# A change to a kernel

A Trainium2 kernel in raw Bass. Each change is traced through the code before it is run; then its result is given, and at the end why.

## The inputs

From the reference program:

~~~python
D_MODEL = 1024
BATCH = 1
SEQ = 1024
DEPTH = 1
DEC_BATCH = 8
DEC_SEQ = 8
PAST_LEN = 8192
PAGE_SIZE = 128
RET_HEADS = 8
RET_DK = 64
RET_DV = D_MODEL // RET_HEADS
RET_CHUNK = 128
ROPE_BASE = 10000.0
LRU_WIDTH = D_MODEL
LRU_BLOCKS = 16
LRU_BW = LRU_WIDTH // LRU_BLOCKS
CONV_W = 4
LRU_C = 8.0
PEER_HEADS = 8
PEER_NKEYS = 128
PEER_N = PEER_NKEYS * PEER_NKEYS
PEER_DKEY = 256
PEER_HALF = PEER_DKEY // 2
PEER_TOPK = 16
PEER_BLOCK = 128
Q_W = RET_HEADS * RET_DK
V_W = RET_HEADS * RET_DV
IN_WIDTH = 2 * Q_W + 2 * V_W + 2 * LRU_WIDTH + 2 * D_MODEL
EPS = 1e-6
kernel_name = "hybrid_retention_rglru_peer_adaln_step"
F32 = jnp.float32
_drawn_inputs = setup_inputs
def setup_inputs(seed: int = 0) -> dict:
    key = jax.random.key(seed)
    ks = jax.random.split(key, 32)
    nrm = lambda k, shape, s: jax.random.normal(k, shape, F32) * s
    gain = lambda k, shape: 1.0 + 0.05 * jax.random.normal(k, shape, F32)
    a0 = jax.random.uniform(ks[17], (DEPTH, LRU_WIDTH), F32, minval=0.9, maxval=0.999)
    return {
        "x_prompt": nrm(ks[0], (BATCH, SEQ, D_MODEL), 1.0),
        "x_sample": nrm(ks[1], (DEC_BATCH, DEC_SEQ, D_MODEL), 1.0),
        "c_prompt": nrm(ks[2], (BATCH, D_MODEL), 1.0),
        "c_sample": nrm(ks[3], (DEC_BATCH, D_MODEL), 1.0),
        "state_ret": nrm(ks[4], (DEPTH, DEC_BATCH, RET_HEADS, RET_DK, RET_DV), 0.5),
        "state_lru": nrm(ks[5], (DEPTH, DEC_BATCH, LRU_WIDTH), 0.5),
        "state_conv": nrm(ks[6], (DEPTH, DEC_BATCH, CONV_W - 1, LRU_WIDTH), 1.0),
        "w_ada": nrm(ks[7], (DEPTH, D_MODEL, 6 * D_MODEL), 0.5 * D_MODEL ** -0.5),
        "b_ada": nrm(ks[8], (DEPTH, 6 * D_MODEL), 0.01),
        "norm1_w": gain(ks[9], (DEPTH, D_MODEL)),
        "w_in": nrm(ks[10], (DEPTH, D_MODEL, IN_WIDTH), D_MODEL ** -0.5),
        "ret_gn_w": gain(ks[11], (DEPTH, V_W)),
        "conv_w": nrm(ks[12], (DEPTH, CONV_W, LRU_WIDTH), CONV_W ** -0.5),
        "conv_b": nrm(ks[13], (DEPTH, LRU_WIDTH), 0.01),
        "lru_wa": nrm(ks[14], (DEPTH, LRU_BLOCKS, LRU_BW, LRU_BW), LRU_BW ** -0.5),
        "lru_ba": nrm(ks[15], (DEPTH, LRU_WIDTH), 0.01),
        "lru_wx": nrm(ks[16], (DEPTH, LRU_BLOCKS, LRU_BW, LRU_BW), LRU_BW ** -0.5),
        "lru_bx": nrm(ks[18], (DEPTH, LRU_WIDTH), 0.01),
        "lru_lambda": jnp.log(a0) - jnp.log1p(-a0),
        "w_out": nrm(ks[19], (DEPTH, D_MODEL, D_MODEL), D_MODEL ** -0.5),
        "norm2_w": gain(ks[20], (DEPTH, D_MODEL)),
        "peer_wq": nrm(ks[21], (DEPTH, D_MODEL, PEER_HEADS * PEER_DKEY), D_MODEL ** -0.5),
        "peer_k1": nrm(ks[22], (DEPTH, PEER_NKEYS, PEER_HALF), PEER_HALF ** -0.5),
        "peer_k2": nrm(ks[23], (DEPTH, PEER_NKEYS, PEER_HALF), PEER_HALF ** -0.5),
        "peer_u": nrm(ks[24], (DEPTH, PEER_N, D_MODEL), D_MODEL ** -0.5),
        "peer_v": nrm(ks[25], (DEPTH, PEER_N, D_MODEL), 1.0),
        "final_norm_w": gain(ks[26], (D_MODEL,)),
    }
def setup_inputs(seed=0):
    import zlib
    import numpy as np
    out = dict(_drawn_inputs(seed))
    spreads = {}
    factors = {'ret_gn_w': 3.738, 'lru_ba': 24.815, 'lru_bx': 8.0}
    for name, (base, spread) in spreads.items():
        noise = np.random.default_rng([zlib.crc32(name.encode()), seed]).standard_normal(out[name].shape)
        drawn = base * np.exp(spread * noise) if base else spread * noise
        out[name] = __import__('jax').numpy.asarray(drawn.astype(out[name].dtype))
    for name, factor in factors.items():
        out[name] = (out[name] * factor).astype(out[name].dtype)
    return out
~~~

## The kernel

This version passes the check below. Parts that the changes do not touch are left out, as marked.

~~~python
import math
from contextlib import ExitStack
import numpy as np
import concourse.bass as bass
from concourse import mybir
F32 = mybir.dt.float32
U32 = mybir.dt.uint32
BF16 = mybir.dt.bfloat16
ALU = mybir.AluOpType
ACT = mybir.ActivationFunctionType
AX = mybir.AxisListType.X
P = 128
D = 1024
KC = D // P
SEQ = 1024
NB, NS = 8, 8
TS = NB * NS
T = SEQ + TS
NT = SEQ // P + 1
TPAD = NT * P
H = 8
DK = 64
CONV = 4
HIST = CONV - 1
FIRST = 2 * P
LATER = SEQ - FIRST
TA = FIRST + TS
CW = DK + DK + P
TOPK = 16
NKEY = 128
EPS = 1e-6
PAST = 8192
CUT = LATER // 2
BANK = 512
STAIRS = ((0, 1, 16, 0), (1, 1, 8, 16), (2, 2, 5, 24), (4, 4, 3, 34), (8, 8, 1, 46))
NCAND = 54
ID_STEP = 2 * NKEY * NKEY
ADA_W = 512
ADA_CH = ADA_W // P
COLS = 4
ROWS = 32 * (COLS - 1) + 1 + NB
NSLAB = 6 * D // ADA_W
EARLY = (2, 3, 0, 1)
NMOD = 6 * KC
SH1, SC1, G1, SH2, SC2, G2 = 0, 8, 16, 24, 32, 40
V_N1, V_N2, V_GN, V_CB, V_CW, V_BA, V_BX, V_LAM, V_FN, NVEC = 0, 1, 2, 3, 4, 8, 9, 10, 11, 12
LOW = -3.0e38
GT = 2 * P
NGRP = SEQ // GT
SG = 0
XG = ((0, GT + TS), (GT + TS, GT), (2 * GT + TS, GT), (3 * GT + TS, GT))
PW = 2 * NKEY
HK = NKEY // 2
VB, SB, VD = 4, 4, 6
QB = P // SB
TURN_AT = 8
EB = 4
NSU = H // 2
NUNIT = NGRP * H + NSU
NDG = NGRP - 1
SAMPLE = NT - 1
NPIECE = 16
LOW_K = 3
LINKS = 13
TKU = 17
FIRST_Q, LAST_Q = -2, 4 * NDG - 3
TILES = (0, SAMPLE) + tuple(range(1, NT - 1))
SLOTS = 14
ORDER = (0, 1, 8, 2, 3, 4, 5, 6, 7)
def width(t):
    return TS if t == SAMPLE else P
def job_starts():
    at, dot0, sum0 = 0, {}, {}
    for t in TILES:
        dot0[t] = at
        at += width(t)
        if t == 1:
            sum0[SAMPLE] = at
            at += width(SAMPLE)
    for t in (NT - 3, NT - 2):
        sum0[t] = at
# ... lines 82 to 88 stand in the diff
HALF_B, END_B = 160, 350
def on_pe(n):
    return n >= PE_FROM and (n - SUM6) % 3 == 2
def pe_jobs(lo, hi):
    return [n for n in range(lo, hi) if on_pe(n)]
def pe_before(n):
    return len(pe_jobs(PE_FROM, n))
def row_slot(n):
    return n % VD if n < WIDE else (n - WIDE) % VW
def row_uses():
    last, uses = {}, []
    for n in range(NJOB):
        before = last.get(row_slot(n))
        uses.append((1 if before is None else uses[before][0] + 1, before))
        last[row_slot(n)] = n
    return uses
ROW_USES = row_uses()
def stages():
# ... lines 107 to 115 stand in the diff
    return rows
def steps(row):
    _, n0, n1, m0, m1, count = row
    first, pieces = int(m0 * NPIECE), int((m1 - m0) * NPIECE)
    for j in range(count):
        yield (range(first + pieces * j // count, first + pieces * (j + 1) // count),
               range(n0 + (n1 - n0) * j // count, n0 + (n1 - n0) * (j + 1) // count))
def placed():
    done, read = [], []
    for row in stages():
        for pieces, cols in steps(row):
            for x in pieces:
                if x % NPIECE == NPIECE - 1:
                    done.append(cols.start)
                if x % NPIECE == 9:
                    read.append(cols.start)
    return done, read
def tables():
    t = np.zeros((TPAD,), np.float32)
    t[:SEQ] = np.arange(SEQ)
    t[SEQ:T] = PAST + np.arange(TS) % NS
    half = DK // 2
    inv = np.power(np.float32(10000.0), -np.arange(half, dtype=np.float32) / np.float32(half)).astype(np.float32)
    ang = (t[:, None] * inv[None]).astype(np.float32).astype(np.float64)
    cos, sin = np.cos(ang), np.sin(ang)
    rope_c = np.concatenate([cos, cos], 1).reshape(NT, P, DK)[list(ORDER)].transpose(1, 0, 2)
    rope_s = np.concatenate([-sin, sin], 1).reshape(NT, P, DK)[list(ORDER)].transpose(1, 0, 2)
    lg = np.log1p(-np.exp2(-5.0 - np.arange(H)))
    n = np.arange(P)
    diff = n[None, :] - n[:, None]
    mask = np.where(diff[None] >= 0, np.exp(np.maximum(diff, 0)[None] * lg[:, None, None]), 0.0)
    m = np.arange(TS)
    sdiff = m[None, :] - m[:, None]
    same = (m[None, :] // NS == m[:, None] // NS) & (sdiff >= 0)
    smask = np.where(same[None], np.exp(np.maximum(sdiff, 0)[None] * lg[:, None, None]), 0.0)
    xi = np.exp((n[None, :] + 1.0) * lg[:, None])
    scale = DK ** -0.5
    zeta = np.exp((P - 1.0 - n[:, None]) * lg[None]) * scale
    szeta = np.exp((NS - 1.0 - (m % NS)[:, None, None]) * lg[None, :, None]) * scale
    szeta = szeta * (m[:, None, None] // NS == np.arange(NB)[None, None, :])
    gch = np.stack([np.exp(P * lg), np.exp(NS * lg)])
    place = np.stack([np.arange(TOPK), np.arange(TOPK)])
    for i0, ni, nj, p0 in STAIRS:
        place[0, i0:i0 + ni] = p0 + nj * np.arange(ni)
    place = place * ID_STEP
    c = {
        "rope_c": rope_c, "rope_s": rope_s,
        "dmask": mask.transpose(1, 0, 2), "smask": smask.transpose(1, 0, 2),
        "xi": np.broadcast_to(xi[None], (DK, H, P)),
        "zeta": zeta, "szeta": szeta,
        "gch": np.broadcast_to(gch[None], (P, 2, H)),
        "ident": np.eye(P),
        "iota": np.broadcast_to(np.arange(P)[None], (P, P)),
        "place": np.broadcast_to(place[None], (P, 2, TOPK)),
    }
    return {k: np.ascontiguousarray(v, dtype=np.float32) for k, v in c.items()}
class Half:
    def __init__(self, sample):
        self.sample = sample
        self.base = 0 if sample else H
        self.n = FIRST if sample else LATER
        self.nt = self.n // P
        self.cols = TA if sample else LATER
        self.tiles = self.nt + 1 if sample else self.nt
        self.rope0 = 0 if sample else FIRST // P + 1
        self.quads = ((0, 2),) if sample else ((0, 4), (4, 6))
        self.low, self.high = ((0, 2), (2, 3)) if sample else self.quads
        self.slices = ((0, TA),) if sample else ((0, CUT), (CUT, LATER))
        self.nst, self.nvar = (10, 1) if sample else (10, 2)
        self.st0, self.sf0, self.sd0 = (0, 0, 0) if sample else (11 * H, 10 * H, H)
        self.so0, self.so = (0, 32) if sample else (32 * H, 16)
        self.lead = 0 if sample else 1
class Chain:
    def __init__(self, eng, sem):
        self.eng, self.sem, self.base, self.k, self.off = eng, sem, 0, 0, None
    def __call__(self, ins):
        self.k += 1
        ins.then_inc(self.sem, 1)
        at = self.base + self.k
        self.eng.wait_ge(self.sem, at if self.off is None else self.off + at)
# ... lines 196 to 198 left out
    def end(self, n):
# ... lines 200 to 203 left out
def program(nc, I, O, S):
# ... lines 205 to 221 left out
    with ctx:
# ... lines 223 to 232 left out
        W = sb(ctx, "W", [P, NKEY, GT])
# ... lines 234 to 241 left out
        bump, top = [0], [NKEY * GT]
# ... lines 243 to 255 left out
        vbuf = sb(ctx, "vbuf", [P, VB, D])
# ... lines 257 to 269 left out
        iota4 = sb(ctx, "iota4", [P, NKEY, 2], BF16)
        oh2 = sb(ctx, "oh2", [P, 2, SB, NKEY], BF16)
# ... lines 272 to 294 left out
        bump[0] = NKEY * GT - 3520
        top_wo = bump[0]
        rope_c, rope_s = early_tile([P, NT, DK]), early_tile([P, NT, DK])
# ... lines 298 to 505 left out
        def half_tiles(z):
# ... lines 507 to 524 left out
            else:
                assert bump[0] <= top_wo - 2 * NKEY
# ... lines 527 to 544 left out
        keys = carve(flat, top_wo - 2 * NKEY, [P, 2, NKEY])
        assert 9 * D + 2 * XW + after_wo <= top_wo - 2 * NKEY
# ... lines 547 to 1061 left out
        with nc.Block() as block:
# ... lines 1063 to 1091 left out
            def _(v):
# ... lines 1093 to 1108 left out
                dl_.end(H)
# ... lines 1110 to 1123 left out
        acc = {SAMPLE: htok[:, 0, :], NT - 3: htok[:, 1, :], NT - 2: htok[:, 0, :]}
# ... lines 1125 to 1137 left out
        sum_bank = {NT - 3: scat, NT - 2: [vflat[:, i * BANK:(i + 1) * BANK] for i in range(2)]}
# ... lines 1139 to 1144 left out
        h_in, v_in = [sem("h_in0"), sem("h_in1")], [sem(f"v_in{i}") for i in range(VB)]
# ... lines 1146 to 1179 left out
        def job(n):
            for t in TILES:
                if DOT0[t] <= n < DOT0[t] + width(t):
                    return "dot", t, n - DOT0[t]
# ... lines 1184 to 1189 left out
            return 8 * (g + 1) + (1 if g >= SG else 0)
        def x2_begin(g):
            return 8 * g + (1 if g > SG else 0)
        def turn_bank(g, t):
            return vflat[:, 0:D] if g > 1 else vflat[:, t * D:(t + 1) * D]
        first_scat = [vflat[:, (2 + h) * BANK:(2 + h) * BANK + SB * HK] for h in range(2)]
        def turns(g, t):
            return 2 * g + t + (1 if g > SG else 0)
        HN_OUT = {2: 48, 3: 16, 4: 64, 5: 32, 6: 80, 7: 48, 8: 32}
        with nc.Block() as block:
            @block.sync
            def _(sp):
                def wq_load(j):
                    if j >= 4:
                        sp.wait_ge(q_ps, j - 3)
                    sp.dma_start(wq[j % 4][:, :, :].rearrange("p k n -> p (k n)"), I["wq"][j % (2 * H)]).then_inc(wq_in[j % 4], 16)
                def x2_store(g):
                    c0, n = XG[g]
                    sp.wait_ge(x2_ready, x2_end(g))
                    sp.dma_start(S["x2"][:, :, c0:c0 + n].rearrange("k p t -> p k t"), x2T[g][:, :, 0:n]).then_inc(x2_out, 16)
                def h_load(t):
                    sp.wait_ge(hn_out[t % 2], HN_OUT[t])
                    home = (t + 1) % 2
                    if t == 3:
                        sp.wait_ge(sum_out, 16)
                    else:
                        sp.wait_ge(used, SUM0[SAMPLE] if t == 2 else DOT0[t - 1])
                    sp.dma_start(htok[:, home, :], S["hn2"][t]).then_inc(h_in[home], 16)
                def v_stream(g, lo, hi):
                    with sp.Fori(lo, hi) as i:
                        for s in range(VB):
                            sp.wait_ge(v_used, g * NKEY + i * VB + (s + 1))
                            sp.dma_start(vbuf[:, s, :], I["peer_v"][bass.ds((i * VB + s) * P, P), :]).then_inc(v_in[s], 16)
                def x3_load(g):
                    c0 = XG[g][0]
                    sp.dma_start(x3[:, :, :], S["x2"][:, :, c0:c0 + GT].rearrange("k p t -> p k t")).then_inc(x2g_in, 16)
                def y_store(g):
                    sp.wait_ge(y_ready, g + 1)
                    sp.dma_start(O["y"][:, :, g * GT:(g + 1) * GT].rearrange("k p t -> p k t"), x3[:, :, :]).then_inc(y_out, 16)
                sp.dma_start(keys[:, :, :], I["keys"]).then_inc(small_in, 16)
                for j in range(3):
                    wq_load(j)
                sp.wait_ge(o2_ready, x2_end(0))
                wq_load(3)
                x2_store(0)
                for j in range(6):
                    w_in_load(sp, 0, j)
                sp.wait_ge(wab_clear, 1)
                wab_load(sp, 0)
                for j in range(4, 16):
                    wq_load(j)
                sp.wait_ge(q_ps, 16)
                sp.wait_ge(tr_ready, 3)
                sp.wait_ge(s_ps, H + NSU)
                sp.wait_ge(x2_out, 16)
                carry_load(sp, 0)
                with sp.Fori(0, H - 1) as f:
                    mix_sync(sp, zB, f, False)
                mix_sync(sp, zB, H - 1, True)
                sp.dma_start(O["conv"], convo[:, :, :]).then_inc(lo_out, 16)
                sp.dma_start(O["lru"], lruo[:, :, :]).then_inc(lo_out, 16)
                sp.wait_ge(st_out, 32 + 48 * H)
                sp.wait_ge(mg_out, 16 + 32 * H)
                mg_load(sp, 2, H - 1, H, mg_in[0])
                for j in range(16, 20):
                    wq_load(j)
                sp.wait_ge(o2_ready, x2_end(1))
                x_load(sp, 2)
                mg_load(sp, 3, 0, H, mg_in[1])
                x2_store(1)
                x_load(sp, 3)
                x2_store(2)
                x2_store(3)
                for j in range(20, 36):
                    wq_load(j)
                h_load(2)
                for j in range(36, 64):
                    wq_load(j)
                for u in range(2):
                    sp.wait_ge(hn_out[u], HN_OUT[6 + u])
# ... lines 1270 to 1276 stand in the diff
                    h_load(2 * g + 3)
                    v_stream(g, 0, cut)
                    if g < NDG - 1:
                        h_load(2 * g + 4)
                    else:
                        sp.wait_ge(idx_ready, NUNIT)
                        sp.dma_start(spare, S["sums"]).then_inc(sum_out, 16)
                        sp.dma_start(xs, S["x2"][:, :, FIRST:TA].rearrange("k p t -> p k t")).then_inc(xs_in, 16)
                    if g:
                        v_stream(g, cut, end - 5)
                        y_store(g - 1)
                        v_stream(g, end - 5, end - 2)
                        sp.wait_ge(y_out, g * 16)
                        x3_load(g)
                        v_stream(g, end - 2, end)
                    else:
                        v_stream(g, cut, end)
                sp.wait_ge(sample_step, SCALED)
                sp.dma_start(O["y"][:, :, SEQ:T].rearrange("k p t -> p k t"), xs).then_inc(xs_in, 16)
                y_store(NDG - 1)
                sp.wait_ge(y_out, NDG * 16)
                x3_load(NDG)
                sp.wait_ge(y_ready, NDG + 1)
                sp.dma_start(O["y"][:, :, NDG * GT:NDG * GT + P].rearrange("k p t -> p k t"), x3[:, :, 0:P]).then_inc(y_out, 16)
                for n in range(2):
                    ks = slice(n * KC // 2, (n + 1) * KC // 2)
                    sp.wait_ge(y_ready, NDG + 2 + n)
                    sp.dma_start(O["y"][ks, :, NDG * GT + P:SEQ].rearrange("k p t -> p k t"), x3[:, ks, P:GT]).then_inc(y_out, 16)
                sp.wait_ge(y_out, 16 * NDG + 48)
                sp.wait_ge(xs_in, 32)
            @block.gpsimd
            def _(g):
                def gather(n):
                    s = row_slot(n)
                    kind, t, col = job(n)
                    slot, u = picks_of(t)
                    if kind == "dot" and col % TOPK == 0 and (t == SAMPLE or t % 2 == 0):
                        g.wait_ge(idx_ready, unit_at(NGRP if t == SAMPLE else t // 2, col // TOPK) + 1)
                    if kind == "sum" and t == SAMPLE and col == 0:
                        g.wait_ge(sidx_ready, 1)
                    if n == WIDE:
                        g.wait_ge(v_used, (NDG - 1) * NKEY + VB + HK)
                    before = ROW_USES[n][1]
                    if before is not None and on_pe(before):
                        g.wait_ge(dg_used, DG0 + pe_before(before) + 1)
                    elif before is not None:
                        g.wait_ge(used, by_vector(before) + 1)
                    hold(g)
                    table = I["peer_u"] if kind == "dot" else I["peer_v"]
                    picked = sidx[:, col:col + 1] if kind == "sum" and t == SAMPLE else eidx[:, slot, u, col:col + 1]
                    g.indirect_dma_start(row_of[s], None, table[:, :], bass.IndirectOffsetOnAxis(ap=picked, axis=0)).then_inc(landed[s], 16)
                def reload(m):
                    at, n = spilled(m), unit(m)[2] * PW
                    g.wait_ge(tk, (m - 2) * TKU + 10)
                    g.wait_ge(sp_out[at % 2], 16 * (at // 2 + 1))
                    g.dma_start(scr[:, m % 2, 0:n], S["sc"][at][:, 0:n]).then_inc(sc_in[m % 2], 16)
                def sample_scores():
                    g.wait_ge(tk, TKU + 10)
                    for u in range(2):
                        g.wait_ge(sp_out[u], 16 * (NSU // 2))
                    g.dma_start(ssc, S["sc"][0:NSU, :, 0:PW].rearrange("j p n -> p j n")).then_inc(ssc_in, 16)
                def sample_rows():
                    g.wait_ge(hn_out[0], HN_OUT[SAMPLE])
                    g.wait_ge(used, DOT0[SAMPLE])
                    g.dma_start(htok[:, 0, :], S["hn2"][SAMPLE]).then_inc(hs_in, 16)
                def reload_at(m):
                    return min(read[m - 2] + 8, done[m - 1] + 1)
                for n in range(NJOB):
                    gather(n)
                    if n == 20:
                        sample_scores()
                    if n == DOT0[SAMPLE] + VD - 2:
                        sample_rows()
                    for m in range(1, NUNIT):
                        if m + 1 >= H + NSU + 2 and m + 1 < NUNIT and n == reload_at(m + 1):
                            reload(m + 1)
            @block.vector
            def _(v):
                dl_(v.tensor_copy(iota4[:, :, :], bc(iota[:, :], 2, [P, NKEY, 2])))
                v.sem_inc(sc_ps, 2)
# ... lines 1357 to 1406 left out
                def piece(x):
# ... lines 1408 to 1411 left out
                    src = src.rearrange("p (t u n) -> p t u n", u=2, n=NKEY)
# ... lines 1413 to 1438 left out
                    elif p == 10:
                        v.wait_ge(tk, at + 10)
                        v.scalar_tensor_tensor(tvf[:, 0, 1, :, :], ti[:, 0, :, :], float(NKEY), bc(place[:, 0, :], 1, [P, 2, TOPK]), ALU.mult, ALU.add)
# ... lines 1442 to 1510 left out
                def picks_low(t):
# ... lines 1512 to 1515 left out
                    dl_(v.tensor_scalar(n[1], e, NKEY - 1, None, ALU.bitwise_and))
# ... lines 1517 to 1570 left out
                def finish(g):
                    v.wait_ge(v_used, g * NKEY + (NKEY + VB))
# ... lines 1573 to 1586 left out
                def tile_finish(e):
# ... lines 1588 to 1590 left out
                    for k in range(KC):
                        if k % COLS == 0:
                            v.wait_ge(et_ready, e * KC // COLS + k // COLS + 1)
                        ins = v.scalar_tensor_tensor(x3[:, k, cols], summed(NT - 3 + e, k), g2T[:, k, 0:1], x3[:, k, cols], ALU.mult, ALU.add)
# ... lines 1595 to 1673 left out
                for n in range(TAIL, NJOB):
                    do_job(n)
                    if n == TAIL + 6:
                        norm(NDG - 2)
                    if n == TAIL + 24:
                        v.tensor_tensor(sel, ident[:, 0:TS], ident[:, TS:P], ALU.add).then_inc(acc_ready, 1)
                    if n == SUM0[NT - 3] + 32:
                        dl_(tile_weights(NT - 2))
                        v.sem_inc(tw_ready, 1)
                    if n == SUM0[NT - 3] + 60:
                        sample_sums()
                    if n == SUM0[NT - 3] + 72:
                        sample_norm()
                    if n == SUM0[NT - 3] + 84:
                        finish(NDG - 1)
                    if n == SUM0[NT - 3] + 96:
                        norm(NDG - 1)
                    if n == SUM0[NT - 3] + P - 1:
                        summed_rows(NT - 3)
                    if n == SUM0[NT - 2] + 24:
                        tile_finish(0)
                    if n == SUM0[NT - 2] + 32:
                        tile_norm(0)
                summed_rows(NT - 2)
# ... lines 1698 to 1700 left out
            def _(act):
# ... lines 1702 to 1754 left out
                def turned_sample():
# ... lines 1756 to 1758 left out
                    for q in range(2):
                        act.dma_start(S["hn2"][NT - 1][q * TS:(q + 1) * TS], stg[0][0:TS, :]).then_inc(hn_out[0], 16)
# ... lines 1761 to 1765 left out
                def gelu(t):
                    n, d = width(t), dots_of(t)
                    act.wait_ge(used, DOT0[t] + n)
                    act.activation(d[:, 0:n], d[:, 0:n], ACT.Gelu_apprx_tanh).then_inc(gelu_ready, 1)
                def hot2(b0, u, i, q):
                    b, h = b0 + i * VB + q, q % 2
                    act.wait_ge(sc_ps, b + 1)
                    act.wait_ge(oh2_ready, b + 1)
                    for n in range(SB):
                        k = i * (VB * SB) + (u * P + q * SB + n)
# ... lines 1776 to 1779 left out
                def evacuate(b0, u, half, i, q, banks=scat):
                    act.wait_ge(sc_ps, b0 + i * VB + (q + 3))
                    act.activation(W[:, half * HK:(half + 1) * HK, bass.ds(i * (VB * SB) + (u * P + q * SB), SB)],
                                   banks[q % 2][:, 0:SB * HK].rearrange("p (t e) -> p e t", t=SB), ACT.Copy).then_inc(w_evac, 1)
                def quarter(i, between=None):
# ... lines 1785 to 1790 left out
                    n = QB // VB
                    for q in range(2):
                        hot2(b0, u, 0, q)
                    for lo, hi in ((0, n // 2), (n // 2, n - 1)):
                        with act.Fori(lo, hi) as k:
                            for q in range(VB):
# ... lines 1797 to 1800 left out
                    for q in range(VB):
# ... lines 1802 to 1856 left out
                def diagonals(lo, hi):
                    for n in pe_jobs(lo, hi):
                        k, (_, t, col) = pe_before(n), job(n)
                        act.wait_ge(tw_ready, TW0 + t - NT + 4)
# ... lines 1861 to 1909 left out
                gelu(NT - 2)
# ... lines 1911 to 1926 left out
            def _(pe):
                pe.sem_inc(v_used, VB)
# ... lines 1929 to 1953 left out
                def scores(m):
                    G, h, nt = unit(m)
                    pe.wait_ge(s_ready, m)
                    if G < NGRP:
                        pe.wait_ge(small_in, 272)
                        pe.wait_ge(qh_ready, 2 * (G * H + h) + 2)
                        for t in range(nt):
                            for u in range(2):
                                lo = t * PW + u * NKEY
                                mm = pe.matmul(tps[:, lo:lo + NKEY], qh[u][:, t * P:(t + 1) * P], keys[:, u, :], start=True, stop=True)
                    else:
                        for u in range(2):
                            lo = (h % 2) * PW + u * NKEY
                            mm = pe.matmul(tps[:, lo:lo + NKEY], qs[:, u, h, :, :].rearrange("p w t -> p (w t)"), keys[:, u, :], start=True, stop=True)
# ... lines 1968 to 2000 left out
                def quarter(i4, scattering, inside=None):
                    g, q4 = divmod(i4, 4)
                    def block_steps(i, clear):
                        for s in range(VB):
                            pe.wait_ge(v_in[s], g * (16 * NKEY // VB) + i * 16 + (q4 * (16 * QB // VB) + 16))
                            e1 = slice(s, s + 1) if clear else bass.ds(i * VB + (q4 * QB + s), 1)
# ... lines 2007 to 2012 left out
                            if scattering:
                                batch(batch0(i4) + i * VB + s, s)
# ... lines 2015 to 2018 left out
                    if inside is not None:
                        hold(pe)
                        with pe.Fori(lo, TURN_AT // VB) as i:
                            block_steps(i, False)
                        lo = TURN_AT // VB
                        inside()
                    hold(pe)
                    with pe.Fori(lo, QB // VB) as i:
                        block_steps(i, False)
                def tile_turn(e):
                    pe.wait_ge(acc_ready, e + 3)
                    hold(pe)
                    for k in range(KC):
                        mm = pe.matmul(summed(NT - 3 + e, k), acc[NT - 3 + e][:, k * P:(k + 1) * P], ident[:, :], start=False, stop=True, skip_group_check=True)
                        if k % COLS == COLS - 1:
                            mm.then_inc(et_ready, 1)
                def weighted_rows(lo, hi):
                    for n in pe_jobs(lo, hi):
                        i, s, (_, t, _) = pe_before(n), row_slot(n), job(n)
                        first = not pe_jobs(max(PE_FROM, SUM0[t]), n)
                        if first and t == NT - 2:
# ... lines 2040 to 2107 left out
                pe.wait_ge(tr_free, NT)
# ... lines 2109 to 2147 left out
SCRATCH = {"mga": (KC, P, TA), "mgb": (KC, P, LATER), "st": (H, DK, P), "x2": (KC, P, T), "hn2": (NT, P, D), "sc": (NUNIT - H, P, 2 * PW), "sums": (P, D)}
def kernel(**inputs):
# ... lines 2150 to 2158 left out
    cuts = [w[:, i * 64:(i + 1) * 64] for i in range(16)]
    rest = [[w[:, 1024 + g * 1024 + f * P:1024 + g * 1024 + (f + 1) * P] for f in range(KC)] for g in range(6)]
    v_, g_ret, x_lru, g_lru, gate_a, gate_b = rest
    w_in = np.stack([np.concatenate([cuts[f], cuts[8 + f], v_[f], x_lru[f], g_lru[f], g_ret[f], gate_a[f], gate_b[f]], axis=1) for f in range(KC)])
# ... lines 2163 to 2189 left out
~~~

## The check

Each version is built for the chip and then run in the instruction-level simulator with its race detector on. The run must end, and the outputs must be finite and agree with the reference within bounds. A version can fail by a data race, a semaphore race, a deadlock, NaN or inf, wrong values, a read of memory that it has not written, or a refusal by the build. The simulator fills memory that was never written with NaN and refuses most reads of bytes that still belong to an earlier tile.

## Change 1, to the kernel above

~~~diff
--- before.py
+++ after.py
@@ -82,7 +82,8 @@
         at += width(t)
     return dot0, sum0, at
 DOT0, SUM0, NJOB = job_starts()
-TAIL = DOT0[NT - 2] + P // 2
+AHEAD = 20
+TAIL = DOT0[NT - 2] + P // 2 + AHEAD
 SUM6, SUM7 = SUM0[NT - 3], SUM0[NT - 2]
 WIDE, VW = TAIL + 24, 11
 PE_FROM, NDIAG = SUM6 + P // 2, 4
@@ -107,9 +108,9 @@
     q = DOT0[2]
     rows = [("p", 0, 0, 0, 4, 4), ("y", 0, 12, 4, 5, 12), ("m", 12, HALF_B, 5, H + NSU, SLOTS * H // 2),
             ("n", HALF_B, END_B, 12, 12, SLOTS * H // 2), ("z", END_B, q, 12, 12, 2 * KC),
-            ("r", q, q, 12, 14, 16), ("s", q, q, 14, 15, 8)]
-    cuts = [q, q + 28, q + 56] + [q + P + 64 * i for i in range(10)]
-    units = [15, 17, 20, 21, 23, 25, 27, 29, 31, 33, 36, 36, 36]
+            ("r", q, q, 12, 14, 16), ("s", q, q + 4, 14, 15, 8)]
+    cuts = [q + 4, q + 36, q + 76] + [q + P + AHEAD + 64 * i for i in range(10)]
+    units = [15, 17, 19.25, 21.25, 23.25, 25.25, 27.25, 29, 31, 33, 35, 36, 36]
     for n, i in enumerate(range(FIRST_Q, LAST_Q + 1)):
         rows.append((i, cuts[n], cuts[n + 1], units[n], units[n + 1], QB))
     assert cuts[-1] == TAIL
@@ -1270,7 +1271,7 @@
                 sp.wait_ge(x2_out, 16 * NGRP)
                 x3_load(0)
                 sp.wait_ge(tk, (H + NSU - 1) * TKU + 10)
-                cut, end = 5 * NKEY // VB // 8, NKEY // VB
+                cut, end = 3 * NKEY // VB // 8, NKEY // VB
                 sp.wait_ge(acc_ready, 1)
                 sp.dma_start(S["sums"], acc[SAMPLE]).then_inc(sum_out, 16)
                 for g in range(NDG):
~~~

### Trace

1. Hunks in order.
   - `AHEAD = 20` raises `TAIL` by 20. `WIDE` and the row-slot map follow.
   - Row "s" gains 4 jobs. `cuts` and `units` change, which moves top-k pieces against dot and sum jobs (`idx_ready`, `reload_at`, `on_pe` inputs).
   - `cut` goes from 20 to 12. This moves `h_load(2g+4)`, and for g=2 the `idx_ready` wait with the `sums` and `xs` loads, inside the `v_in`/`v_used` stream.

2. Job numbers: tile 0 is 0..127, SAMPLE dots 128..191, tile 1 192..319, SAMPLE sums 320..383, so q = `DOT0[2]` = 384. Then `DOT0[6]` = q+512, `DOT0[7]` = q+640 and `SUM6` = q+768 = 1152. `TAIL` = q+724 = 1108 (was 1088). Cuts relative to q are 4, 36, 76, 148, 212, 276, 340, 404, 468, 532, 596, 660, 724. The last equals `TAIL`, so `assert cuts[-1] == TAIL` holds. Row "s" ends at q+4, where the cuts begin, so no job is skipped.

3. Does `WIDE` = 1132 break slot reuse? Job 1132 takes slot 0, whose previous user is 1128. `ROW_USES` computes this and the gather waits on `by_vector(before) + 1`. The first wide gather still waits `v_used` >= 256+4+64 = 324. `PE_FROM` = 1216 stays after it. Closed by that computed wait; the addresses in `row_of` are left out.

4. Does `cut` = 12 stall the stream? Twelve iterations cover PE quarter 4g and half of 4g+1. `h_load(2g+4)` then wants `used` >= `DOT0[2g+3]` = q+128+256g. Row 4g ends at q+148+256g, so it includes that job. The row is needed from q+256+256g, inside row 4g+2. The earlier cut puts the load ahead of that use. `h_load(3)` precedes `v_stream(0, ...)`, and tile 3 begins in row 0 at q+128. Both close.

5. For g=2, `sp.wait_ge(idx_ready, NUNIT)` wants 36 units after half of quarter 9 is streamed. Row i=8 takes units 35 to 36 while quarter 8 needs only iterations 0..7. That wait alone makes no cycle, if unit 35 can finish.

6. Unit deadlines. `gather` holds the first column of each head of an even tile: `g.wait_ge(idx_ready, unit_at(..., col // TOPK) + 1)`. `NUNIT` = 36. The stage rows put group 0 first, then sample units up to H+NSU = 12, so groups 1, 2, 3 are units 12..19, 20..27, 28..35. The body of `unit_at` is left out, but the rows "m" (ending at H+NSU before the last SAMPLE jobs) and "r" (starting at 12) agree with this order.

7. Group 1, head 7: job q+112 needs 20 units. Row i=0 runs 19.25 to 21.25 over q+76..q+148. First piece is 308, 32 pieces over 32 steps, so piece 319 is in step 11, cols starting q+100. In time.

8. Group 2, head 7: job q+368 needs 28 units. Row i=4 starts at piece 436 with 28 pieces. After steps 0..13, 436+28*14//32 = 448, so piece 447 is done before step 14, which holds q+368. Exactly in time.

9. Group 3: `DOT0[6]` = q+512. Head 5 at q+592 needs 34 units; row i=7 is going 33 to 35 and passes 34 at about q+564. Head 6 at q+608 needs 35, reached by q+596. Head 7 at q+624 needs 36. Row i=8 is (q+596, q+660, 35, 36): first = 560, 16 pieces, 32 steps of 2 jobs. Job q+624 sits in step 14. Pieces given through step 14 end below 560+16*15//32 = 567, so only pieces 0..6 of unit 35.

10. Could `idx_ready` for unit 35 rise that early? Piece 10 of a unit still waits on `tk` and combines `ti` with `place`, so the indices do not exist before it. Piece 10 is in step 21 (q+638), piece 15 in step 31 (q+658). The old table had 36 units by q+576, well ahead of q+624.

11. Cycle: GpSimd stops in `gather(q+624)`, waiting for `idx_ready` 36. VectorE runs its queue in order and stops in step 14 at job q+624, whose row never lands. The pieces that raise `idx_ready` stand behind that job. Neither an earlier gather nor the PE can supply the count.

12. Reloads follow `placed()` and move with the table; they add nothing ahead of this. The deadlock depends only on counts, so it occurs on every schedule. No race was found in the printed lines. Forecast: a hang in tile 6's last head.

Verdict before the run: it deadlocks (chance of passing: 14 in 100).

### Result

The version deadlocked.

~~~text
DeadlockException: Deadlock detected!
simulate(): machine quiescent with 10 timeline(s) still parked — deadlock:
  Core 0: DVE waits for PL, PL waits for DVE.
  The program has branches, so an instruction said to be still to come may never run.
  Core 0: DVE is stuck at I-16055 (CustomDveAnt, kernel.py:1489): landed0 (Sem206) is 2688 and must be >= 2704. PL I-7457 (DMACopy, kernel.py:1328) would add 16, but comes 2 instructions after I-7454, where PL is stuck; 46 more instructions would add to it.
  Core 0: PL is stuck at I-7454 (EventSemaphore, just before kernel.py:1328): idx_ready (Sem203) is 35 and must be >= 36. DVE I-16214 (TensorReduce, kernel.py:1395) would add 1, but comes 126 instructions after I-16055, where DVE is stuck.
  Core 0: PE is stuck at I-28191 (RegisterAlu, just before kernel.py:2000): s4_oh_ready (Sem228) is 335 and must be >= 336. DVE I-16059 (TensorTensor, kernel.py:1557) would add 1, but comes 4 instructions after I-16055, where DVE is stuck; 48 more instructions would add to it.
  Core 0: ACT is stuck at I-29733 (FusedRegOps, just before kernel.py:1783): s4_sc_ps (Sem229) is 337 and must be >= 338. PE I-281
~~~

## Trying a fix

Steps 9 to 11 found it. PL waits for `idx_ready` 36 but sees 35; DVE's `landed0` 2704 is job q+624, and its own increment stands 126 instructions later. PE only follows. The `units` entry at q+596 must supply 36 before job q+624.

~~~diff
--- before.py
+++ after.py
@@ -111,5 +111,5 @@
             ("r", q, q, 12, 14, 16), ("s", q, q + 4, 14, 15, 8)]
     cuts = [q + 4, q + 36, q + 76] + [q + P + AHEAD + 64 * i for i in range(10)]
-    units = [15, 17, 19.25, 21.25, 23.25, 25.25, 27.25, 29, 31, 33, 35, 36, 36]
+    units = [15, 17, 19.25, 21.25, 23.25, 25.25, 27.25, 29, 31, 33, 36, 36, 36]
     for n, i in enumerate(range(FIRST_Q, LAST_Q + 1)):
         rows.append((i, cuts[n], cuts[n + 1], units[n], units[n + 1], QB))
~~~

Row i=7 now places 48 pieces over 32 steps from q+532, the same density as the old table, so unit 35 ends by q+594 and the gather of q+624 can proceed. Reloads follow `placed()` and stay before that gather. The remaining risk is a fault behind the hang: with `cut` at 12 the loads into `spare` and `xs` come earlier in the stream, and the owners of those bytes stand in left-out lines. Chance of passing: 74 in 100.

The patched version passed the check.

The patched version passed, so the late unit was the only fault the check met; it was not run on a chip. The patch cures it by placing the pieces earlier, with no new wait. It gives up the late slope in row i=8, and keeps `AHEAD`, the moved `cuts` and `cut` at 12, none of which was tested alone. That the loads into `spare` and `xs` are safe at their new place rests on that run alone, since the owners of those bytes stand in left-out lines.

## Why change 1 failed

A count that a gather waits for and that VectorE raises has to be issued by VectorE before the VectorE job that uses the gathered row, because both queues run in order. The Trainium skill's PSUM page calls the VectorE and GpSimd queues strict FIFO, so a chip would hang as well. Before the change, `units` reached 36 at q+576, 48 jobs ahead of the job that waits for it.

The trace in hindsight. The forecast was right, by the right cause; steps 9 to 11 decided it. One aside in step 1 is false: the inputs of `on_pe` do not move, since `PE_FROM` and `SUM6` depend neither on `AHEAD` nor on the stage table, and the table from q on meets only dot jobs, not sum jobs. The forecast does not rest on it.

Step 6 inferred the body of `unit_at`, which is left out; the wait for 36 in the message settles it for this unit. Step 10 could not see which piece raises `idx_ready`; the message places that TensorReduce after the stuck VectorE instruction. Step 5's open condition, that unit 35 can finish, failed in the changed version. The hang left `row_of`, open in step 3, unsettled, since it came before `WIDE`; the patched version then ran through those jobs without a fault.

To carry over. When a schedule table moves producer work against numbered jobs on one in-order engine, compute for every unit the job at which the piece that raises its count is issued, and compare it with the first job whose gather waits for that unit, the last head of the last group included.
